# A change to a kernel

A Trainium2 kernel in raw Bass. Each change is traced through the code before it is run; then its result is given, and at the end why.

## The inputs

From the reference program:

~~~python
D_MODEL = 1024
BATCH = 1
SEQ = 512
DEPTH = 2
HEAD_DIM = 64
BLOCK = 128
DIFF_HEADS = 6
DIFF_QK_DIM = HEAD_DIM // 2
DIFF_V_DIM = HEAD_DIM
DIFF_WIDTH = DIFF_HEADS * DIFF_V_DIM
GMLP_GROUPS = 4
GMLP_GROUP_DIM = 64
GMLP_WIDTH = GMLP_GROUPS * GMLP_GROUP_DIM
CHUNK = 128
SWA_HEADS = 6
SWA_KV_HEADS = 2
SWA_GROUP = SWA_HEADS // SWA_KV_HEADS
SWA_WIDTH = SWA_HEADS * HEAD_DIM
WINDOW = 128
MIX_WIDTH = DIFF_WIDTH + GMLP_WIDTH + SWA_WIDTH
IN_SIZES = (DIFF_HEADS * 2 * DIFF_QK_DIM, DIFF_HEADS * 2 * DIFF_QK_DIM, DIFF_WIDTH,
            GMLP_WIDTH, GMLP_WIDTH,
            SWA_WIDTH, SWA_KV_HEADS * HEAD_DIM, SWA_KV_HEADS * HEAD_DIM)
IN_WIDTH = 384 + 384 + 384 + 256 + 256 + 384 + 128 + 128
D_FF = ((-(-8 * D_MODEL // 3) + 255) // 256) * 256
PLE_DIM = 256
N_ATTN_HEADS = DIFF_HEADS + SWA_HEADS
ALIBI_MAX_EXP = 8.0
EPS = 1e-6
NEG_INF = -1e30
RET_HEADS = 4
RET_DK = 128
RET_DV = 128
RET_CHUNK = 128
RET_THETA = 10000.0
DIL_HEADS = 8
DIL_DH = 64
def setup_inputs(seed=0):
    out = dict(first_inputs(seed))
    for name, value in second_inputs(seed + 1).items():
        if name != "x":
            out[name + "_2"] = value
    return out
def setup_inputs(seed=0):
    import zlib
    import numpy as np
    out = dict(_drawn_inputs(seed))
    spreads = {}
    factors = {'lam_q2': 6.723,
     'gmlp_ln_b': 4.587,
     'swa_sinks': 5.18,
     'g_ple_gate': 3.877,
     'ffn_pre_norm_2': 4.539,
     'gla_b_a_2': 5.654,
     'ffn_post_norm_2': 4.741}
    for name, (base, spread) in spreads.items():
        noise = np.random.default_rng([zlib.crc32(name.encode()), seed]).standard_normal(out[name].shape)
        drawn = base * np.exp(spread * noise) if base else spread * noise
        out[name] = __import__('jax').numpy.asarray(drawn.astype(out[name].dtype))
    for name, factor in factors.items():
        out[name] = (out[name] * factor).astype(out[name].dtype)
    return out
~~~

## The kernel

This version passes the check below. Parts that the changes do not touch are left out, as marked.

~~~python
import math
from contextlib import ExitStack
import numpy as np
import concourse.bass as bass
from concourse import mybir
F32 = mybir.dt.float32
F32R = mybir.dt.float32r
I32 = mybir.dt.int32
ACT = mybir.ActivationFunctionType
ALU = mybir.AluOpType
AX = mybir.AxisListType
P = 128
D = 1024
S = 512
KT = D // P
TB = S // P
EPS = 1e-6
NEG = -1e30
FT = 2816 // P
LAYERS = 2
RING = 4
# ... lines 22 to 28 left out
STAT, BCAST = 0, 1
LIN = (2, 3, 4, 5)
BACK = (2, 0, 3, 4, 5, 1, 6, 7)
# ... lines 32 to 39 stand in the diff
    s = np.exp2(-8.0 * k / 12)
    return s[6:], s[:6]
# ... lines 42 to 52 stand in the diff
class Linear:
    def __init__(self, n, u0, e0, m0, moving):
        self.n, self.u0, self.e0, self.m0, self.moving = n, u0, e0, m0, moving
def plan():
    u, e, m, out = 0, len(LIN), 0, {}
    for name, n, banks, moving in linears():
# ... lines 59 to 62 left out
    at, n = {}, 0
# ... lines 64 to 70 left out
        at[name] = n
# ... lines 72 to 77 left out
def program(nc, x_in, p_in, weights, cols_in, gmlp_in, dist_in, ident_in, rotary_in,
            ret_dil_in, gla_in, wa2_in, y_out):
    lin, UNITS = plan()
    col_at, NCOL = column_layout()
    with ExitStack() as ctx:
        def sb(name, shape, dt=F32):
            return ctx.enter_context(nc.sbuf_tensor(name, shape, dt))
        def sem(name):
            return ctx.enter_context(nc.semaphore(name))
        x = sb("x", [P, KT, S])
        mvh = sb("mvh", [P, KT, S], F32R)
        mvl = sb("mvl", [P, KT, S], F32R)
        big = sb("big", [P, 28, S])
# ... lines 91 to 98 left out
        ones = sb("ones", [P, P])
        rstd_b = sb("rstd_b", [P, S])
        diag = sb("diag", [P, TB, P])
        small = sb("small", [P, 320])
        g1, u1, s1 = scr[:, 0:2, :], scr[:, 2:4, :], scr[:, 4:6, :]
        sq = scr[:, 6:10, :]
# ... lines 105 to 124 left out
        var4, rstd4, neg_half = small[:, 128:132], small[:, 132:136], small[:, 136:137]
# ... lines 126 to 129 left out
        banks = [ctx.enter_context(nc.psum_tensor(f"bank{i}", [P, 512], F32)) for i in range(8)]
        x_loaded, p_loaded = [sem(f"x_loaded{i}") for i in range(4)], sem("p_loaded")
        cols_loaded = sem("cols_loaded")
        tables, consts = sem("tables"), sem("consts")
# ... lines 134 to 140 stand in the diff
        mv_hi, mv_lo = sem("mv_hi"), sem("mv_lo")
        x_ready = sem("x_ready")
        y_ready = sem("y_ready")
        ones_set = sem("ones_set")
        dve_chain, act_chain = sem("dve_chain"), sem("act_chain")
        sq_ready, sq_used, sums_done = sem("sq_ready"), sem("sq_used"), sem("sums_done")
        var_ready, rstd_done, bcast_done = sem("var_ready"), sem("rstd_done"), sem("bcast_done")
        y_scaled, y_taken = sem("y_scaled"), sem("y_taken")
# ... lines 149 to 151 left out
        gate_sig, z_ready = sem("gate_sig"), sem("z_ready")
# ... lines 153 to 180 left out
        def ge(eng, s, v):
            if not isinstance(v, int) or v > 0:
                eng.wait_ge(s, v)
# ... lines 184 to 214 left out
        def col(name, k=0, n=1):
            return cols[:, col_at[name] + k:col_at[name] + k + n]
# ... lines 217 to 291 left out
        B_DENSE = 13
# ... lines 293 to 320 left out
        NORM = {}
# ... lines 322 to 324 left out
        for l in range(LAYERS):
            for n in ("b_pre_in", "b_mix_in", "b_post_in"):
                NORM[f"{n}{l}"] = len(NORM)
        NORM["final"] = len(NORM)
# ... lines 329 to 343 stand in the diff
                        f"b_post_in{l}": f"b_mix{l}"})
        XIN = {k: XR[v] for k, v in XIN.items()}
# ... lines 346 to 379 left out
        def _(pool):
# ... lines 381 to 385 left out
            def splits(until):
                u0 = done[0]
                turns = (until - u0) // RING
                if turns:
                    with pool.Fori(0, turns) as t:
                        for j in range(RING):
                            split(t * RING + u0 + j, (u0 + j) % RING)
                for u in range(u0 + turns * RING, until):
                    split(u, u % RING)
                done[0] = until
# ... lines 396 to 448 left out
            def retention_units():
# ... lines 450 to 462 left out
                for h in range(RET_H):
                    at = slice(4 * h, 4 * h + 4)
                    pool.wait_ge(ret_var, h + 1)
# ... lines 466 to 494 stand in the diff
                    add_squares("a_in0", 2, 4)
                    splits(4)
                    add_squares("a_in0", 4, KT)
                    root("a_in0")
# ... lines 499 to 509 stand in the diff
                add_squares(f"a_ffn_out{l}", 0, KT - 1)
# ... lines 511 to 514 left out
                add_squares(gate, 2, 4)
# ... lines 516 to 526 stand in the diff
                up_to(name)
# ... lines 528 to 531 left out
        def _(act):
            chain = Chain(act, act_chain)
            def weight_hi(slot, loads):
                act.wait_ge(w_loaded[slot], loads)
                nc.scalar.activation(w_hi[:, slot, :], w_raw[:, slot, :], ACT.Copy).then_inc(w_hi_ready, 1)
            def after_unit(L, t, s):
                act.wait_ge(unit_done, t * RING + L.u0 + s + 1)
                loads = (L.u0 + s + RING) // RING + 1
                weight_hi((L.u0 + s) % RING, t * 16 + 16 * loads)
            def plain_units(L, beside=None):
# ... lines 542 to 544 left out
                unit_loop(act, 8, lambda t, s: after_unit(L, t, s))
# ... lines 546 to 554 stand in the diff
                    act.wait_ge(unit_done, up.u0 + n // 4 + 1)
                else:
                    act.wait_ge(ple_done, 6 * l + 3 * (n // 4) + n % 4 + 1)
                nc.scalar.activation(big[:, n, :], banks[LIN[n % 4]][:, :], ACT.Copy).then_inc(e_taken, 1)
            def moving_from_x(name, gain):
                L = lin[name]
                gate = name.startswith("a_gate")
                after_ffn = DOWN_BEFORE.get(name)
                if after_ffn is None:
                    ge(act, unit_done, L.u0 - 2 if gate else L.u0)
                for k in range(KT):
                    if gate and 1 <= k <= 4:
                        take_e(int(name[-1]), k + 3)
                    if gate and k in (1, 5):
                        after_unit(lin[f"a_ple_up{name[-1]}"], 0, k // 5)
                    if after_ffn and k == 3:
                        after_unit(lin[after_ffn], 0, FT - 1)
                    if name in XIN:
                        act.wait_ge(x_ready, XIN[name] + k + 1)
# ... lines 574 to 582 stand in the diff
                    after_unit(L, t, s)
                    if s % 2 == 0:
                        act.wait_ge(bank_free, t * RING + L.e0 + s + 1)
                        ring = (s // 2) % 2
                        nc.scalar.activation(s1[:, ring, :], g1[:, ring, :], ACT.Silu).then_inc(silu_done, 1)
# ... lines 588 to 788 left out
            def gla():
# ... lines 790 to 796 left out
                emit_gated(2 * LAYERS + TB + TB - 1, 0, 8, TB - 1)
# ... lines 798 to 804 stand in the diff
                for s in range(9):
# ... lines 806 to 811 left out
                for n in range(SLOTS):
# ... lines 813 to 828 stand in the diff
                act.wait_ge(p_lo, l + 1)
                for n in range(8):
                    if n < 7:
# ... lines 832 to 854 stand in the diff
                else:
# ... lines 856 to 873 left out
                ffn_in(f"b_post_in{l}")
# ... lines 875 to 895 stand in the diff
            def enter(name, gain, update=None):
                L = lin[name]
                for k in range(KT + 1):
                    if update is not None and k < KT:
                        update(k)
                    if k:
                        dve.wait_ge(mv_hi, L.m0 + k)
                        nc.vector.scalar_tensor_tensor(out=mvl[:, k - 1, :], in0=x[:, k - 1, :],
# ... lines 904 to 929 stand in the diff
                        dve.wait_ge(out_done, 7 * ffn_no(name) + k + 1)
                    else:
                        dve.wait_ge(unit_done, lin[name].u0 + FT)
                    nc.vector.scalar_tensor_tensor(out=x[:, k, :], in0=banks[BACK[k]][:, :], scalar=0.5,
                                                   in1=x[:, k, :], op0=ALU.mult, op1=ALU.add).then_inc(x_ready, 1)
                return update
            def add_mix(L):
                def update(k):
                    dve.wait_ge(unit_done, L.u0 + k + 1)
                    nc.vector.tensor_tensor(x[:, k, :], banks[BACK[k]][:, :], x[:, k, :],
                                            ALU.add).then_inc(x_ready, 1)
# ... lines 941 to 1318 left out
            def gla(m0):
# ... lines 1320 to 1345 left out
                gated_low(TB - 1, m0, scr[:, 8:10, :])
# ... lines 1347 to 1355 stand in the diff
                        lam(l)
                    evacuate(l, s)
                for n in range(SLOTS):
# ... lines 1359 to 1371 stand in the diff
                dve.wait_ge(y_taken, 8 * (l + 1))
# ... lines 1373 to 1391 stand in the diff
                if l == 0:
                    rstd_ready("b_mix_in0")
                    nc.vector.tensor_copy(rstd_b[:, :], banks[BCAST][:, :]).then_inc(rstd_spread, 1)
# ... lines 1395 to 1408 left out
                update = add_down(f"b_post_out{l}")
# ... lines 1410 to 1412 left out
            for k in range(KT):
                nc.vector.scalar_tensor_tensor(out=y[:, k, :], in0=x[:, k, :], scalar=col("final", k),
                                               in1=banks[BCAST][:, :], op0=ALU.mult,
# ... lines 1416 to 1426 stand in the diff
                def body(t, s):
                    slot = (L.u0 + s) % RING
                    pe.wait_ge(w_lo_ready, t * RING + L.u0 + s + 1)
                    bank = banks[BACK[s] if name in back else LIN[s % 4]]
                    if name not in back:
                        pe.wait_ge(bank_free, t * RING + L.e0 + s - 3)
                    for k in range(8):
# ... lines 1434 to 1471 stand in the diff
                        pe.wait_ge(w_lo_ready, L.u0 + k + 1)
                        pe.wait_ge(bank_free, L.e0 + k - 3)
                        if name.startswith("a_gate"):
                            pe.wait_ge(e_taken, 8 * int(name[-1]) + 5 + k)
                        for i in range(k + 1):
                            of_x(k, i)
# ... lines 1478 to 1484 stand in the diff
                    if j == 2:
                        spread(name)
                if L.n == 2 * FT:
                    rest(L, body, RING, 1)
                    s = L.n - 1
                    pe.wait_ge(w_lo_ready, L.u0 + s + 1)
                    pe.wait_ge(bank_free, L.e0 + s - 3)
                    for i in range(KT):
                        k = (hidden_slot(name) + i) % KT
                        last = three(banks[LIN[s % 4]], (L.u0 + s) % RING, k, k, i == 0, i == KT - 1)
                        if i == 3:
# ... lines 1496 to 1507 stand in the diff
                    body(0, i)
# ... lines 1509 to 1513 left out
            def from_cat(name):
                L, body = wide(name)
                pe.wait_ge(mv_lo, L.m0 + L.moving)
# ... lines 1517 to 1816 left out
            def partial(l, i, k0, k1):
                out = lin[f"a_out{l}"]
                if k0 == 0:
                    pe.wait_ge(w_lo_ready, out.u0 + i + 1)
                    if i < 2:
                        pe.wait_ge(bank_free, lin[f"a_in{l}"].e0 + 17 + i)
                for k in range(k0, k1):
                    if i == 0 and k < 5:
                        pe.wait_ge(mv_lo, moved(l, ("d0", "d1", "d2", "g0", "g1")[k]) + 1)
                    last = three(banks[BACK_A[i]], (out.u0 + i) % RING, k, k, k == 0, k == KT - 1)
                if k1 == KT:
                    last.then_inc(unit_done, 1)
            def attention_tail(l):
# ... lines 1830 to 1840 left out
                pe.wait_ge(mv_lo, moved(l, "w2") + 1)
                transpose_out(w_block(l, TB - 1), [banks[MISC]], 3, onorm[:, 1:2, :])
                partial(l, 3, 0, 5)
# ... lines 1844 to 1851 stand in the diff
                    last = nc.tensor.transpose(dst[m // 4][:, (m % 4) * P:(m % 4 + 1) * P],
# ... lines 1853 to 1865 left out
            def values_beside(l, s):
                if s in (7, 8):
                    pe.wait_ge(bank_free, lin[f"a_in{l}"].e0 + s)
                    transpose_value(f"a{l}", s - 7, banks[4 + s - 7])
# ... lines 1870 to 1907 left out
            def gla():
                pe.wait_ge(kt_copied, GLA_H)
                pe.wait_ge(gsc_masked, GLA_H)
                for b in range(TB + 1):
# ... lines 1912 to 1939 left out
                    if b:
                        r = b - 1
                        transpose_out(GLA_BLOCK0 + r, [banks[4 + 2 * (r % 2)], banks[5 + 2 * (r % 2)]], 8,
# ... lines 1943 to 1957 stand in the diff
                sum_squares(f"a_ffn_out{l}")
                ple_tile(l, 3)
                pe.wait_ge(y_taken, 8 * l + BACK.index(BCAST) + 1)
# ... lines 1961 to 1971 stand in the diff
                    for n in range(DIL_GROUPS + RET_SLOTS):
# ... lines 1973 to 1977 left out
                else:
                    from_x("b_mix_in1", beside_gla)
                    pe.wait_ge(bank_free, lin["b_mix_in1"].e0 + lin["b_mix_in1"].n)
# ... lines 1981 to 2027 left out
    at, n = column_layout()
# ... lines 2029 to 2107 left out
~~~

## The check

Each version is built for the chip and then run in the instruction-level simulator with its race detector on. The run must end, and the outputs must be finite and agree with the reference within bounds. A version can fail by a data race, a semaphore race, a deadlock, NaN or inf, wrong values, a read of memory that it has not written, or a refusal by the build. The simulator fills memory that was never written with NaN and refuses most reads of bytes that still belong to an earlier tile. The race detector takes semaphore waits and drains, with what follows from them, as order. Queue order serves between TensorE's matmuls and transposes, except in the row-tile case below; on another engine it does not order a compute instruction's write after an earlier compute instruction's read, whatever the distance. It also counts as data races, when nothing orders them, two engines on one PSUM bank and 32-partition quadrant, reads included; two matmuls from different row tiles of one tiling mode into one bank and quadrant; and two Pool instructions in which different Q7 cores both read or both write the same 16 partitions, the cores being counted from each operand's start partition. A wait on an engine's compute instruction covers its earlier compute instructions. Most reads of SBUF or PSUM bytes last written under another tensor's name are refused, padding included.

## Change 1, to the kernel above

~~~diff
--- before.py
+++ after.py
@@ -32,8 +32,10 @@
 SCORE = (0, 1, 6, 7)
 OUT, MISC = 5, 7
 OUT_B, MISC_B = 7, 1
-BACK_A = (2, 3, 0, 1, 4, 5, 6, 7)
+BACK_A = (2, 3, 0, 1, 4, 5, 6, 7, 2, 3, 4)
 A_TILES = tuple(range(9)) + (11, 12, 13, 14, 15, 16, 17, 9, 10)
+HALF = (slice(0, S // 2), slice(S // 2, S))
+SPLIT_FROM = 5
 B_TILES = tuple(range(24, 28)) + tuple(range(16, 24)) + tuple(range(16))
 def slopes():
     k = np.arange(1, 13, dtype=np.float32)
@@ -42,11 +44,11 @@
 def linears():
     out = []
     for l in range(LAYERS):
-        out += [(f"a_in{l}", 18, 18, 8), (f"a_out{l}", 8, 0, 9), (f"a_ffn_in{l}", 2 * FT, 2 * FT, 8),
-                (f"a_ffn_out{l}", FT, 0, FT), (f"a_ple_up{l}", 2, 0, 0), (f"a_gate{l}", 8, 8, 8)]
+        out += [(f"a_in{l}", 18, 18, 16 if l else 8), (f"a_out{l}", 8, 0, 9), (f"a_ffn_in{l}", 2 * FT, 2 * FT, 16),
+                (f"a_ffn_out{l}", FT, 0, FT), (f"a_ple_up{l}", 2, 0, 0), (f"a_gate{l}", 8, 11, 8)]
     for l in range(LAYERS):
         n, cat = ((28, 8), (25, 4))[l]
-        out += [(f"b_pre_in{l}", 2 * FT, 2 * FT, 8), (f"b_pre_out{l}", FT, 0, FT),
+        out += [(f"b_pre_in{l}", 2 * FT, 2 * FT, 8 if l else 16), (f"b_pre_out{l}", FT, 0, FT),
                 (f"b_mix_in{l}", n, n, 8), (f"b_mix_out{l}", 8, 0, cat),
                 (f"b_post_in{l}", 2 * FT, 2 * FT, 8), (f"b_post_out{l}", FT, 0, FT)]
     return out
@@ -134,7 +136,7 @@
         out_stored = sem("out_stored")
         w_loaded = [sem(f"w_loaded{i}") for i in range(RING)]
         w_hi_ready, w_lo_ready = sem("w_hi_ready"), sem("w_lo_ready")
-        unit_done = sem("unit_done")
+        unit_done, half_done = sem("unit_done"), sem("half_done")
         mv_free = sem("mv_free")
         out_done = sem("out_done")
         bank_free = sem("bank_free")
@@ -329,15 +331,40 @@
         DIRECT = {"final": 5}
         for l in range(LAYERS):
             DIRECT.update({f"a_out{l}": KT - 1, f"a_ffn_out{l}": KT - 1, f"a_ple{l}": KT - 1})
-        SUMS, n_sums = {}, 0
+        SPLIT_POST = [f"{n}{l}" for l in range(LAYERS) for n in ("a_out", "a_ple")]
+        SPLIT_PRE = ["a_ffn_in0", "a_in1", "a_ffn_in1", "b_pre_in0"]
+        SQUARES, SQ, USED, STEP, SUMS, n_sq, n_used, n_step, n_sums = {}, {}, {}, {}, {}, 0, 0, 0, 0
         for n in NORM:
-            if n not in DIRECT:
-                n_sums += 1
-            SUMS[n] = n_sums
-        XR = {}
+            if n in SPLIT_POST:
+                parts = [(k, None) for k in range(SPLIT_FROM)] + [(k, h) for h in (0, 1) for k in range(SPLIT_FROM, KT)]
+            elif n in SPLIT_PRE:
+                parts = [(k, h) for h in (0, 1) for k in range(KT)]
+            else:
+                parts = [(k, None) for k in range(KT)]
+            SQUARES[n], SQ[n], USED[n], STEP[n], SUMS[n] = parts, n_sq, n_used, n_step, n_sums
+            n_sq += len(parts)
+            n_used += len(parts) - (2 if n in SPLIT_POST else 0)
+            n_step += 2 if n in SPLIT_POST else 1
+            n_sums += 2 if n in SPLIT_POST else n not in DIRECT
+        def part(half):
+            return slice(0, S) if half is None else HALF[half]
+        def blocks(half):
+            return range(TB) if half is None else range(2 * half, 2 * half + 2)
+        def used(name, i):
+            return USED[name] + i - (name in SPLIT_POST and i > KT - 1)
+        def sq_at(name, i):
+            k, half = SQUARES[name][i]
+            return sq[:, k % 4, part(half)]
+        def last_square(name, half):
+            return SQUARES[name].index((KT - 1, half))
+        GATE_ITEMS = SQUARES["a_ple0"]
+        def half_before(l, name):
+            return 6 * l + (3 if name == "a_gate" else 0)
+        XR, n_xr = {}, 0
         for n in [f"a_{k}{l}" for l in range(LAYERS) for k in ("mix", "ffn", "ple")] + [
                 f"b_{k}{l}" for l in range(LAYERS) for k in ("pre", "mix", "post")]:
-            XR[n] = 8 * len(XR)
+            XR[n] = n_xr
+            n_xr += 16 if n[0] == "a" and n[2] in "mp" else 8
         XIN = {"a_in1": "a_ple0", "b_pre_in0": "a_ple1", "b_pre_in1": "b_post0"}
         for l in range(LAYERS):
             XIN.update({f"a_ffn_in{l}": f"a_mix{l}", f"a_gate{l}": f"a_ffn{l}", f"b_mix_in{l}": f"b_pre{l}",
@@ -466,29 +493,46 @@
                     nc.gpsimd.tensor_tensor(sm_y[:, at], ret_vars[:, at], neg_half.broadcast_to([P, TB]),
                                             ALU.pow).then_inc(ret_rstd, 1)
             acc = diag[:, :, :].rearrange("p a b -> p (a b)")
-            def add_squares(name, k0, k1):
-                n = NORM[name]
-                for k in range(max(k0, 1), k1):
-                    pool.wait_ge(sq_ready, 8 * n + k + 1)
+            def add_squares(name, i0, i1):
+                base = SQ[name]
+                for i in range(i0, i1):
+                    k, half = SQUARES[name][i]
+                    at = acc[:, part(half)]
+                    if k == 0:
+                        continue
+                    pool.wait_ge(sq_ready, base + i + 1)
                     if k == 1:
-                        nc.gpsimd.tensor_tensor(acc, sq[:, 0, :], sq[:, 1, :], ALU.add).then_inc(sq_used, 2)
+                        nc.gpsimd.tensor_tensor(at, sq_at(name, i - 1), sq_at(name, i), ALU.add).then_inc(sq_used, 2)
                     else:
-                        pool.wait_ge(sq_used, 8 * n + k)
-                        nc.gpsimd.tensor_tensor(acc, acc, sq[:, k % 4, :], ALU.add).then_inc(sq_used, 1)
-            def root(name):
-                n = NORM[name]
-                pool.wait_ge(var_ready, n + 1)
+                        pool.wait_ge(sq_used, used(name, i))
+                        nc.gpsimd.tensor_tensor(at, at, sq_at(name, i), ALU.add).then_inc(sq_used, 1)
+            def root(name, half=None):
+                n = STEP[name]
+                at = slice(0, TB) if half is None else slice(2 * half, 2 * half + 2)
+                pool.wait_ge(var_ready, n + 1 + (half or 0))
                 ge(pool, bcast_done, n)
-                nc.gpsimd.tensor_tensor(rstd4, var4, neg_half.broadcast_to([P, TB]), ALU.pow).then_inc(rstd_done, 1)
+                nc.gpsimd.tensor_tensor(rstd4[:, at], var4[:, at], neg_half.broadcast_to([P, at.stop - at.start]),
+                                        ALU.pow).then_inc(rstd_done, 1)
+            def second_half(name, following):
+                u0, post = lin[following].u0, SPLIT_FROM
+                add_squares(name, post - 1, post + 2)
+                root(name, 0)
+                splits(u0 + 2)
+                add_squares(name, post + 3, post + 4)
+                splits(u0 + 3)
+                add_squares(name, post + 4, post + 5)
+                splits(u0 + 4)
+                add_squares(following, 0, 4)
+                root(name, 1)
+                add_squares(following, 4, 16)
+                root(following)
             def up_to(name):
                 splits(lin[name].u0 + RING)
                 add_squares(name, 0, KT)
                 root(name)
             for l in range(LAYERS):
                 a, out = lin[f"a_in{l}"], lin[f"a_out{l}"]
-                if l:
-                    up_to("a_in1")
-                else:
+                if l == 0:
                     splits(2)
                     add_squares("a_in0", 0, 2)
                     splits(3)
@@ -499,11 +543,10 @@
                 splits(a.u0 + 9 + RING)
                 for n in range(max(UNIT_SLOT.values()) + 1):
                     attention_slot(l, n)
-                for k in range(KT - 1):
+                for k in range(SPLIT_FROM):
                     splits(out.u0 + RING + k + 1)
-                    add_squares(f"a_out{l}", k, k + 1)
-                root(f"a_out{l}")
-                up_to(f"a_ffn_in{l}")
+                    add_squares(f"a_out{l}", k, min(k + 1, SPLIT_FROM - 1))
+                second_half(f"a_out{l}", f"a_ffn_in{l}")
                 gate = f"a_gate{l}"
                 u0 = lin[gate].u0
                 splits(u0 + 1)
@@ -516,11 +559,11 @@
                 splits(u0 + 4)
                 add_squares(gate, 4, KT)
                 root(gate)
-                for k in range(KT):
+                for k in range(SPLIT_FROM):
                     splits(u0 + RING + k)
-                    add_squares(f"a_ple{l}", k - 1, k)
-                root(f"a_ple{l}")
-            up_to("b_pre_in0")
+                    add_squares(f"a_ple{l}", max(k - 1, 0), k)
+                splits(u0 + RING + SPLIT_FROM)
+                second_half(f"a_ple{l}", "b_pre_in0" if l else "a_in1")
             up_to("b_mix_in0")
             retention_units()
             for name in ("b_post_in0", "b_pre_in1", "b_mix_in1", "b_post_in1"):
@@ -546,9 +589,14 @@
                 for s in range(8, L.n):
                     after_unit(L, 0, s)
                     beside(s)
-            def square(norm, k, src):
-                ge(act, sq_used, 8 * norm + k - 3)
-                nc.scalar.activation(sq[:, k % 4, :], src, ACT.Square).then_inc(sq_ready, 1)
+            def square(name, i, src):
+                if name in SPLIT_POST:
+                    ge(act, sq_used, USED[name] + min(i - 3, RING))
+                elif name not in SPLIT_PRE:
+                    ge(act, sq_used, USED[name] + i - 3)
+                elif i % KT >= RING:
+                    act.wait_ge(sq_used, USED[name] + i - 3)
+                nc.scalar.activation(sq_at(name, i), src, ACT.Square).then_inc(sq_ready, 1)
             def take_e(l, n):
                 up = lin[f"a_ple_up{l}"]
                 if n % 4 == 3:
@@ -574,9 +622,32 @@
                     else:
                         act.wait_ge(x_loaded[k // 2], 16)
                     nc.scalar.activation(mvh[:, k, :], x[:, k, :], ACT.Copy, scale=col(gain, k)).then_inc(mv_hi, 1)
-                    square(NORM[name], k, x[:, k, :])
+                    square(name, k, x[:, k, :])
                     if name == "a_in0" and k in (0, 2, 4):
                         weight_hi(k // 2 + 1, 16)
+            def move(name, gain, i):
+                k, half = SQUARES[name][i]
+                act.wait_ge(x_ready, XIN[name] + i + 1)
+                nc.scalar.activation(mvh[:, k, part(half)], x[:, k, part(half)], ACT.Copy,
+                                     scale=col(gain, k)).then_inc(mv_hi, 1)
+            def square_x(name, i):
+                k, half = SQUARES[name][i]
+                square(name, i, x[:, k, part(half)])
+            def second_half(L, taken, following, gain):
+                i = SPLIT_FROM
+                taken(i + 3)
+                after_unit(L, 0, i)
+                taken(i + 4)
+                move(following, gain, 0)
+                after_unit(L, 0, i + 1)
+                square_x(following, 0)
+                move(following, gain, 1)
+                square_x(following, 1)
+                taken(i + 5)
+                after_unit(L, 0, i + 2)
+                for i in range(2, 16):
+                    move(following, gain, i)
+                    square_x(following, i)
             def ffn_in(name):
                 L, f0 = lin[name], FFN[name]
                 def body(t, s):
@@ -798,7 +869,8 @@
             weight_hi(0, 16)
             act.wait_ge(cols_loaded, 16)
             for l in range(LAYERS):
-                moving_from_x(f"a_in{l}", f"a_pre{l}")
+                if l == 0:
+                    moving_from_x("a_in0", "a_pre0")
                 act.dma_start(tab[:, 1280:2560], dist_in).then_inc(tables, 16)
                 act.dma_start(tab[:, 0:1280], gmlp_in[l]).then_inc(tables, 16)
                 L = lin[f"a_in{l}"]
@@ -813,16 +885,22 @@
                     attention_slot(l, n)
                 window_high(l, TB - 1)
                 L = lin[f"a_out{l}"]
-                for i in range(8):
-                    if i < 7:
-                        after_unit(L, 0, i)
+                def out_taken(i):
+                    k, half = SQUARES[f"a_out{l}"][i]
+                    if half == 0:
+                        act.wait_ge(half_done, half_before(l, "a_out") + k - SPLIT_FROM + 1)
                     else:
-                        act.wait_ge(unit_done, L.u0 + 8)
-                    square(NORM[f"a_out{l}"], i, banks[BACK_A[i]][:, :])
-                    nc.scalar.activation(y[:, i, :], banks[BACK_A[i]][:, :], ACT.Copy,
-                                         scale=col(f"a_post{l}", i)).then_inc(y_scaled, 1)
-                after_unit(L, 0, 7)
-                moving_from_x(f"a_ffn_in{l}", f"a_pre_ffn{l}")
+                        act.wait_ge(unit_done, L.u0 + k + 1)
+                    src = banks[BACK_A[i]][:, part(half)]
+                    square(f"a_out{l}", i, src)
+                    nc.scalar.activation(y[:, k, part(half)], src, ACT.Copy,
+                                         scale=col(f"a_post{l}", k)).then_inc(y_scaled, 1)
+                for i in range(SPLIT_FROM):
+                    after_unit(L, 0, i)
+                    out_taken(i)
+                for i in range(SPLIT_FROM, KT):
+                    out_taken(i)
+                second_half(L, out_taken, f"a_ffn_in{l}", f"a_pre_ffn{l}")
                 act.dma_start(y[:, 0:2, :], p_in[l]).then_inc(p_loaded, 16)
                 ffn_in(f"a_ffn_in{l}")
                 ffn_out(f"a_ffn_out{l}", f"a_ffn_in{l}")
@@ -832,23 +910,37 @@
                         act.wait_ge(out_done, 7 * ffn_no(f"a_ffn_out{l}") + n + 1)
                     else:
                         act.wait_ge(unit_done, lin[f"a_ffn_out{l}"].u0 + FT)
-                    square(NORM[f"a_ffn_out{l}"], n, banks[BACK[n]][:, :])
+                    square(f"a_ffn_out{l}", n, banks[BACK[n]][:, :])
                 after_unit(lin[f"a_ffn_out{l}"], 0, FT - 1)
                 for n in range(4):
                     take_e(l, n)
                 moving_from_x(f"a_gate{l}", f"a_gate{l}")
                 L = lin[f"a_gate{l}"]
-                for i in range(8):
-                    after_unit(L, 0, i)
+                def sigmoid(i):
+                    at = part(GATE_ITEMS[i][1])
                     act.wait_ge(bank_free, L.e0 + i + 1)
-                    nc.scalar.activation(s1[:, i % 2, :], g1[:, i % 2, :], ACT.Sigmoid).then_inc(gate_sig, 1)
+                    nc.scalar.activation(s1[:, i % 2, at], g1[:, i % 2, at], ACT.Sigmoid).then_inc(gate_sig, 1)
+                def z_taken(i):
+                    k, half = GATE_ITEMS[i]
+                    act.wait_ge(z_ready, 11 * l + i + 1)
+                    square(f"a_ple{l}", i, y[:, k, part(half)])
+                def gate_taken(i):
+                    sigmoid(i)
+                    z_taken(i)
+                for i in range(KT):
+                    if i < SPLIT_FROM:
+                        after_unit(L, 0, i)
+                    sigmoid(i)
                     if i:
-                        act.wait_ge(z_ready, 8 * l + i)
-                        square(NORM[f"a_ple{l}"], i - 1, y[:, i - 1, :])
-                act.wait_ge(z_ready, 8 * l + 8)
-                square(NORM[f"a_ple{l}"], 7, y[:, 7, :])
+                        z_taken(i - 1)
+                z_taken(KT - 1)
+                if l:
+                    second_half(L, gate_taken, "b_pre_in0", "b_pre0")
+                else:
+                    second_half(L, gate_taken, "a_in1", "a_pre1")
             for l in range(LAYERS):
-                moving_from_x(f"b_pre_in{l}", f"b_pre{l}")
+                if l:
+                    moving_from_x("b_pre_in1", "b_pre1")
                 if l == 0:
                     act.dma_start(tab[:, :], ret_dil_in).then_inc(tables, 16)
                     act.dma_start(y[:, 0:4, :], rotary_in).then_inc(tables, 16)
@@ -875,21 +967,25 @@
                 ffn_out(f"b_post_out{l}", f"b_post_in{l}", tail=4 if l else 0)
             for k in range(KT):
                 act.wait_ge(x_ready, XR["b_post1"] + k + 1)
-                square(NORM["final"], k, x[:, k, :])
+                square("final", k, x[:, k, :])
         @block.vector
         def _(dve):
             chain = Chain(dve, dve_chain)
             def rsqrt(out, src, scale, n):
                 inverse_root(nc.vector, chain, out, src, scale, sm_x[:, 0:n], sm_t[:, 0:n])
-            def variance(name):
-                if name in DIRECT:
-                    dve.wait_ge(sq_used, 8 * (NORM[name] + 1))
+            def variance(name, half=None):
+                if half is None and name in DIRECT:
+                    dve.wait_ge(sq_used, USED[name] + KT)
                 else:
-                    dve.wait_ge(sums_done, SUMS[name])
-                nc.vector.tensor_scalar(var4, banks[STAT][:, 0:TB], 1.0 / D, EPS, ALU.mult, ALU.add).then_inc(var_ready, 1)
+                    dve.wait_ge(sums_done, SUMS[name] + 1 + (half or 0))
+                at = slice(0, TB) if half is None else slice(2 * half, 2 * half + 2)
+                nc.vector.tensor_scalar(var4[:, at], banks[STAT][:, at], 1.0 / D, EPS, ALU.mult,
+                                        ALU.add).then_inc(var_ready, 1)
+            def spread_ready(name, half=None):
+                dve.wait_ge(bcast_done, STEP[name] + 1 + (half or 0))
             def rstd_ready(name):
                 variance(name)
-                dve.wait_ge(bcast_done, NORM[name] + 1)
+                spread_ready(name)
             def rstd(name):
                 rstd_ready(name)
                 chain(nc.vector.tensor_copy(rstd_b[:, :], banks[BCAST][:, :]))
@@ -904,26 +1000,47 @@
                                                        scalar=col(gain, k - 1), in1=mvh[:, k - 1, :].bitcast(F32),
                                                        op0=ALU.mult, op1=ALU.subtract).then_inc(mv_lo, 1)
             def post(name, gain=None):
-                def scaled_to_bank(k):
-                    out = banks[6 + k % 2][:, :]
-                    if gain is None:
-                        last = nc.vector.tensor_tensor(out, y[:, k, :], banks[BCAST][:, :], ALU.mult)
-                    else:
-                        last = nc.vector.scalar_tensor_tensor(out=out, in0=y[:, k, :], scalar=col(gain, k),
-                                                              in1=banks[BCAST][:, :], op0=ALU.mult, op1=ALU.mult)
-                    last.then_inc(dve_chain, 1)
-                    chain.n += 1
-                def update(k):
+                def update(k, half=None):
+                    at, h0 = part(half), KT * (half or 0)
+                    def scaled_to_bank(k):
+                        out, rstd = banks[6 + k % 2][:, at], banks[STAT if half else BCAST][:, at]
+                        if gain is None:
+                            last = nc.vector.tensor_tensor(out, y[:, k, at], rstd, ALU.mult)
+                        else:
+                            last = nc.vector.scalar_tensor_tensor(out=out, in0=y[:, k, at], scalar=col(gain, k),
+                                                                  in1=rstd, op0=ALU.mult, op1=ALU.mult)
+                        last.then_inc(dve_chain, 1)
+                        chain.n += 1
                     if k == 0:
                         scaled_to_bank(0)
                     own = chain.n
                     if k + 1 < KT:
                         if k:
-                            dve.wait_ge(x_ready, XR[name] + k)
+                            dve.wait_ge(x_ready, XR[name] + h0 + k)
                         scaled_to_bank(k + 1)
                     dve.wait_ge(dve_chain, own)
-                    nc.vector.tensor_tensor(x[:, k, :], banks[6 + k % 2][:, :], x[:, k, :], ALU.add).then_inc(x_ready, 1)
+                    nc.vector.tensor_tensor(x[:, k, at], banks[6 + k % 2][:, at], x[:, k, at],
+                                            ALU.add).then_inc(x_ready, 1)
                 return update
+            def enter_halves(name, gain, norm, update, beside):
+                L = lin[name]
+                def low(k, half):
+                    at = part(half)
+                    dve.wait_ge(mv_hi, L.m0 + KT * half + k + 1)
+                    nc.vector.scalar_tensor_tensor(out=mvl[:, k, at], in0=x[:, k, at], scalar=col(gain, k),
+                                                   in1=mvh[:, k, at].bitcast(F32), op0=ALU.mult,
+                                                   op1=ALU.subtract).then_inc(mv_lo, 1)
+                for half in range(2):
+                    spread_ready(norm, half)
+                    for k in range(KT + 1):
+                        if k < KT:
+                            update(k, half)
+                            if half == 0:
+                                beside(k)
+                        if k:
+                            low(k - 1, half)
+                        if half == 0 and k == 5:
+                            variance(norm, 1)
             def add_down(name):
                 def update(k):
                     if k < 7:
@@ -1347,9 +1464,9 @@
             nc.vector.memset(ones[:, :], 1.0).then_inc(ones_set, 1)
             chain(nc.vector.memset(small[:, :], 0.0))
             nc.vector.memset(neg_half, -0.5).then_inc(bank_free, len(LIN))
-            update = None
             for l in range(LAYERS):
-                enter(f"a_in{l}", f"a_pre{l}", update)
+                if l == 0:
+                    enter("a_in0", "a_pre0")
                 rstd(f"a_in{l}")
                 for s in range(9):
                     if s == 5:
@@ -1359,13 +1476,17 @@
                     attention_slot(l, n)
                 window_normalised(l, TB - 1)
                 window_low(l, TB - 1)
-                rstd_ready(f"a_out{l}")
-                dve.wait_ge(y_scaled, 8 * (l + 1))
-                enter(f"a_ffn_in{l}", f"a_pre_ffn{l}", post(f"a_mix{l}"))
+                variance(f"a_out{l}", 0)
+                dve.wait_ge(y_scaled, 11 * l + 8)
+                mixed = post(f"a_mix{l}")
+                def second_taken(k):
+                    if k == 5:
+                        dve.wait_ge(y_scaled, 11 * (l + 1))
+                enter_halves(f"a_ffn_in{l}", f"a_pre_ffn{l}", f"a_out{l}", mixed, second_taken)
                 rstd(f"a_ffn_in{l}")
                 ffn_out(f"a_ffn_out{l}", ffn_in(f"a_ffn_in{l}"))
                 for n in range(KT):
-                    dve.wait_ge(sq_ready, 8 * NORM[f"a_ffn_out{l}"] + n + 1)
+                    dve.wait_ge(sq_ready, SQ[f"a_ffn_out{l}"] + n + 1)
                     nc.vector.tensor_scalar(y[:, n, :], banks[BACK[n]][:, :], col(f"a_post_ffn{l}", n), None,
                                             ALU.mult).then_inc(y_taken, 1)
                 rstd_ready(f"a_ffn_out{l}")
@@ -1373,19 +1494,45 @@
                 enter(f"a_gate{l}", f"a_gate{l}", post(f"a_ffn{l}"))
                 rstd(f"a_gate{l}")
                 L = lin[f"a_gate{l}"]
-                for i in range(9):
-                    if i < 8:
-                        dve.wait_ge(unit_done, L.u0 + i + 1)
-                        nc.vector.tensor_tensor(g1[:, i % 2, :], banks[LIN[i % 4]][:, :], rstd_b[:, :],
-                                                ALU.mult).then_inc(bank_free, 1)
+                def gate_taken(i):
+                    k, half = GATE_ITEMS[i]
+                    if half == 0:
+                        dve.wait_ge(half_done, half_before(l, "a_gate") + k - SPLIT_FROM + 1)
+                    else:
+                        dve.wait_ge(unit_done, L.u0 + k + 1)
+                    at = part(half)
+                    nc.vector.tensor_tensor(g1[:, i % 2, at], banks[LIN[i % 4]][:, at], rstd_b[:, at],
+                                            ALU.mult).then_inc(bank_free, 1)
+                def gated(i):
+                    k, half = GATE_ITEMS[i]
+                    at = part(half)
+                    dve.wait_ge(gate_sig, 11 * l + i + 1)
+                    nc.vector.tensor_tensor(y[:, k, at], s1[:, i % 2, at], big[:, k, at],
+                                            ALU.mult).then_inc(z_ready, 1)
+                for i in range(KT):
+                    gate_taken(i)
                     if i:
-                        dve.wait_ge(gate_sig, 8 * l + i)
-                        nc.vector.tensor_tensor(y[:, i - 1, :], s1[:, (i - 1) % 2, :], big[:, i - 1, :],
-                                                ALU.mult).then_inc(z_ready, 1)
-                rstd_ready(f"a_ple{l}")
-                update = post(f"a_ple{l}", f"a_ple{l}")
+                        gated(i - 1)
+                gated(KT - 1)
+                gate_taken(8)
+                variance(f"a_ple{l}", 0)
+                gated(8)
+                gate_taken(9)
+                def second_taken(k):
+                    if k == 0:
+                        gated(9)
+                    if k == 1:
+                        gate_taken(10)
+                    if k == 2:
+                        gated(10)
+                if l:
+                    enter_halves("b_pre_in0", "b_pre0", "a_ple1", post("a_ple1", "a_ple1"), second_taken)
+                else:
+                    enter_halves("a_in1", "a_pre1", "a_ple0", post("a_ple0", "a_ple0"), second_taken)
+            update = None
             for l in range(LAYERS):
-                enter(f"b_pre_in{l}", f"b_pre{l}", update)
+                if l:
+                    enter("b_pre_in1", "b_pre1", update)
                 rstd(f"b_pre_in{l}")
                 ffn_out(f"b_pre_out{l}", ffn_in(f"b_pre_in{l}"))
                 enter(f"b_mix_in{l}", f"b_mix{l}", add_down(f"b_pre_out{l}"))
@@ -1416,11 +1563,12 @@
                                                op1=ALU.mult).then_inc(y_ready, 1)
         @block.tensor
         def _(pe):
-            def three(bank, slot, tile, k, first, last):
+            def three(bank, slot, tile, k, first, last, half=None):
                 hi, lo = w_hi[:, slot, tile * P:(tile + 1) * P], w_lo[:, slot, tile * P:(tile + 1) * P]
-                nc.tensor.matmul(bank[:, :], hi, mvh[:, k, :], start=first, stop=False)
-                nc.tensor.matmul(bank[:, :], hi, mvl[:, k, :], start=False, stop=False)
-                return nc.tensor.matmul(bank[:, :], lo, mvh[:, k, :], start=False, stop=last)
+                at = part(half)
+                nc.tensor.matmul(bank[:, at], hi, mvh[:, k, at], start=first, stop=False)
+                nc.tensor.matmul(bank[:, at], hi, mvl[:, k, at], start=False, stop=False)
+                return nc.tensor.matmul(bank[:, at], lo, mvh[:, k, at], start=False, stop=last)
             def wide(name):
                 L = lin[name]
                 back = [f"b_mix_out{l}" for l in range(LAYERS)]
@@ -1434,38 +1582,71 @@
                         last = three(bank, slot, k, k, k == 0, k == 7)
                     last.then_inc(unit_done, 1)
                 return L, body
-            def sum_squares(name):
-                n = NORM[name]
+            def sum_squares(name, half=None):
+                base, bs = SQ[name], blocks(half)
                 first = DIRECT.get(name, KT)
-                pe.wait_ge(sq_used, 8 * n + first)
-                for b in range(TB):
-                    last = nc.tensor.matmul(banks[STAT][:, b:b + 1], diag[:, b, :], ones[:, 0:1], start=(b == 0),
+                end = last_square(name, half) + 1 if half is not None else len(SQUARES[name])
+                pe.wait_ge(sq_used, used(name, end - (KT - first)))
+                for b in bs:
+                    last = nc.tensor.matmul(banks[STAT][:, b:b + 1], diag[:, b, :], ones[:, 0:1], start=(b == bs[0]),
                                             stop=(first == KT), skip_group_check=True)
-                for k in range(first, KT):
-                    pe.wait_ge(sq_ready, 8 * n + k + 1)
-                    for b in range(TB):
-                        last = nc.tensor.matmul(banks[STAT][:, b:b + 1], sq[:, k % 4, b * P:(b + 1) * P], ones[:, 0:1],
-                                                start=False, stop=(k == KT - 1), skip_group_check=True)
-                if first == KT:
+                for i in range(end - (KT - first), end):
+                    pe.wait_ge(sq_ready, base + i + 1)
+                    for j, b in enumerate(bs):
+                        last = nc.tensor.matmul(banks[STAT][:, b:b + 1], sq_at(name, i)[:, j * P:(j + 1) * P],
+                                                ones[:, 0:1], start=False, stop=(i == end - 1), skip_group_check=True)
+                if first == KT or half is not None:
                     last.then_inc(sums_done, 1)
                 else:
                     last.then_inc(sq_used, KT - first)
-            def spread(name):
+            def spread(name, half=None):
                 if NORM[name] == 0:
                     pe.wait_ge(consts, 16)
-                pe.wait_ge(rstd_done, NORM[name] + 1)
-                for b in range(TB):
-                    last = nc.tensor.matmul(banks[BCAST][:, b * P:(b + 1) * P], rstd4[:, b:b + 1].broadcast_to([P, P]),
+                pe.wait_ge(rstd_done, STEP[name] + 1 + (half or 0))
+                for b in blocks(half):
+                    last = nc.tensor.matmul(banks[STAT if half else BCAST][:, b * P:(b + 1) * P], rstd4[:, b:b + 1].broadcast_to([P, P]),
                                             ident[:, :], start=True, stop=True)
                 last.then_inc(bcast_done, 1)
-            def from_x(name, beside=None, units=None):
+            def halves(norm, product):
+                for half in range(2):
+                    for i in range(SPLIT_FROM, KT):
+                        for k in range(KT):
+                            last = product(i, k, half)
+                            if half and i == SPLIT_FROM + 1 and k == 4:
+                                spread(norm, 0)
+                        last.then_inc(unit_done if half else half_done, 1)
+                        if half and i == SPLIT_FROM:
+                            if norm.startswith("a_out"):
+                                pe.wait_ge(y_scaled, 11 * int(norm[-1]) + BACK_A.index(BCAST) + 1)
+                            sum_squares(norm, 0)
+            def from_x(name, beside=None, units=None, after=None):
                 L, body = wide(name)
+                half, m0 = None, L.m0
                 def of_x(j, k):
-                    last = three(banks[LIN[j]], (L.u0 + j) % RING, k, k, k == 0, k == KT - 1)
-                    if k == KT - 1:
+                    last = three(banks[LIN[j]], (L.u0 + j) % RING, k, k, k == 0, k == KT - 1, half)
+                    if k == KT - 1 and half != 0:
                         last.then_inc(unit_done, 1)
+                if name in SPLIT_PRE:
+                    half = 0
+                    for k in range(KT):
+                        pe.wait_ge(mv_lo, m0 + k + 1)
+                        for j in range(min(k, RING)):
+                            of_x(j, k)
+                        if k < RING:
+                            pe.wait_ge(w_lo_ready, L.u0 + k + 1)
+                            if after.startswith("a_ple"):
+                                pe.wait_ge(bank_free, L.e0 - 2 + min(k, 2))
+                            else:
+                                pe.wait_ge(y_scaled, 11 * int(after[-1]) + 9 + min(k, 2))
+                            for i in range(k + 1):
+                                of_x(k, i)
+                        if k == 3:
+                            sum_squares(after, 1)
+                        if k == 5:
+                            spread(after, 1)
+                    half, m0 = 1, m0 + KT
                 for k in range(KT - 3):
-                    pe.wait_ge(mv_lo, L.m0 + k + 1)
+                    pe.wait_ge(mv_lo, m0 + k + 1)
                     for j in range(min(k, RING)):
                         of_x(j, k)
                     if k < RING:
@@ -1478,7 +1659,7 @@
                 for j in range(RING):
                     for k in range(KT - 3, KT):
                         if j == 0:
-                            pe.wait_ge(mv_lo, L.m0 + k + 1)
+                            pe.wait_ge(mv_lo, m0 + k + 1)
                         of_x(j, k)
                     if j == 0:
                         sum_squares(name)
@@ -1496,12 +1677,13 @@
                             last.then_inc(mv_free, 1)
                     last.then_inc(unit_done, 1)
                     return
-                if beside is None:
+                if beside is None and units is None:
                     rest(L, body, RING)
                     return
                 for s in range(RING, units or L.n):
                     body(0, s)
-                    beside(s)
+                    if beside is not None:
+                        beside(s)
             def rest(L, body, done, tail=0):
                 head = (L.n - tail - done) % RING
                 for i in range(done, done + head):
@@ -1844,8 +2026,26 @@
                 pe.wait_ge(mv_lo, moved(l, "w3") + 1)
                 for i in range(RING):
                     partial(l, i, 5, KT)
-                for i in range(RING, KT):
-                    partial(l, i, 0, KT)
+                partial(l, RING, 0, KT)
+                out = lin[f"a_out{l}"]
+                def product(i, k, half):
+                    if k == 0 and half == 0:
+                        pe.wait_ge(w_lo_ready, out.u0 + i + 1)
+                    n = i + 3 * half
+                    if k == 0 and half:
+                        pe.wait_ge(y_scaled, 11 * l + BACK_A.index(BACK_A[n]) + 1)
+                    return three(banks[BACK_A[n]], (out.u0 + i) % RING, k, k, k == 0, k == KT - 1, half)
+                halves(f"a_out{l}", product)
+            def gate_units(l):
+                L = lin[f"a_gate{l}"]
+                def product(i, k, half):
+                    if k == 0 and half == 0:
+                        pe.wait_ge(w_lo_ready, L.u0 + i + 1)
+                    n = i + 3 * half
+                    if k == 0:
+                        pe.wait_ge(bank_free, L.e0 + n - 3)
+                    return three(banks[LIN[n % 4]], (L.u0 + i) % RING, k, k, k == 0, k == KT - 1, half)
+                halves(f"a_ple{l}", product)
             def transpose_out(block_n, dst, tiles, src):
                 pe.wait_ge(onorm_ready, block_n + 1)
                 for m in range(tiles):
@@ -1943,15 +2143,11 @@
                                       scr[:, 4 + 2 * (r % 2):6 + 2 * (r % 2), :])
             pe.wait_ge(ones_set, 1)
             for l in range(LAYERS):
-                from_x(f"a_in{l}", lambda s: values_beside(l, s), 9)
+                from_x(f"a_in{l}", lambda s: values_beside(l, s), 9, "a_ple0" if l else None)
                 for n in range(SLOTS):
                     attention_slot(l, n)
                 attention_tail(l)
-                pe.wait_ge(y_scaled, 8 * l + BACK_A.index(STAT) + 1)
-                sum_squares(f"a_out{l}")
-                pe.wait_ge(y_scaled, 8 * l + BACK_A.index(BCAST) + 1)
-                spread(f"a_out{l}")
-                from_x(f"a_ffn_in{l}")
+                from_x(f"a_ffn_in{l}", after=f"a_out{l}")
                 down(f"a_ffn_out{l}")
                 for n in range(3):
                     ple_tile(l, n)
@@ -1961,11 +2157,10 @@
                 spread(f"a_ffn_out{l}")
                 for n in range(4, 8):
                     ple_tile(l, n)
-                from_x(f"a_gate{l}")
-                sum_squares(f"a_ple{l}")
-                spread(f"a_ple{l}")
+                from_x(f"a_gate{l}", units=SPLIT_FROM)
+                gate_units(l)
             for l in range(LAYERS):
-                from_x(f"b_pre_in{l}")
+                from_x(f"b_pre_in{l}", after=None if l else "a_ple1")
                 down(f"b_pre_out{l}")
                 if l == 0:
                     from_x("b_mix_in0", beside_mixer, B_DENSE)
~~~

### Trace

1. Hunks in order.
- `BACK_A` grows to 11 entries; `HALF`, `SPLIT_FROM = 5` are new.
- `linears()`: 16 moving counts for `a_in1`, `a_ffn_in*`, `b_pre_in0`; 11 evacuations for `a_gate*`.
- Semaphore `half_done` is new.
- Tables `SQUARES`, `SQ`, `USED`, `STEP`, `SUMS`, `XR` replace multiples of 8.
- Pool: `add_squares`, `root`, `second_half` over column halves of `acc`, `var4`, `rstd4`.
- ACT: `square`, `move`, `second_half`, `out_taken`, gate items (`sq`, `mvh`, `y`, `s1`).
- DVE: `variance`, `post`, `enter_halves`, gate items (banks 0, 1, 6, 7, `g1`, `mvl`).
- PE: `three`, `sum_squares`, `spread`, `halves`, the half phase of `from_x`, `gate_units`.

2. Item tables. A split post norm has items 0..4 full, 5..7 = tiles 5..7 half 0, 8..10 = the same tiles half 1. A split pre norm has 16 items. Pool gives 2 at k=1 and 1 for every other added item: for `a_out`, items 0..6 give 7, items 8 and 9 give 9; items 7 and 10 go direct to PE. `n_used += len(parts) - 2` = 9 agrees. A pre norm gives 8 + 8 = 16. `used(name, 8)` = USED+7 after item 6, `used(name, 10)` = USED+9 after item 9. Both match.

3. PSUM banks of `a_out`. Items use banks 2,3,0,1,4,5,6,7,2,3,4. Does PE overwrite a bank ACT still reads? Half 1 waits `11 * l + BACK_A.index(BACK_A[n]) + 1`: bank 2 waits 1, bank 3 waits 2, bank 4 waits 5. The copy follows the square on ACT, so both readers are covered. Half 0 is in banks 5, 6, 7, so no bank holds PE writing one half while ACT reads the other. `sum_squares(norm, 0)` waits y_scaled 11l+4, covering banks 0 (item 2) and 1 (item 3).

4. The first half's root. `sum_squares(a_out, 0)`: end = 8, waits sq_used USED+7, reads diag blocks 0 and 1, then item 7 at sq_ready base+8. `variance(.., 0)` reads `STAT[:, 0:2]`; Pool `root(name, 0)` writes `rstd4[:, 0:2]`; PE `spread(norm, 0)` at half 1, i=6, k=4 writes bank 1 columns 0:256. ACT supplies item 7 after half_done 3, all before PE's wait. No cycle.

5. Order of squares on ACT. `second_half` issues items 8, 9, then `square_x(following, 0)`, `square_x(following, 1)`, then item 10. The increments are therefore base+9, +10, +11 (following 0), +12 (following 1), +13 (item 10). PE waits for item 10 with `sq_ready, base + i + 1` = base+11, which following item 0 already satisfies. Does PE read `sq[:, 3, 256:512]` early? `sum_squares(after, 1)` stands at k == 3 behind `pe.wait_ge(mv_lo, m0 + 4)`. That comes from `low(3, 0)`, which waited `mv_hi` m0+4, from `move(following, gain, 3)`, issued on ACT after `taken(i + 5)`. A wait on a compute instruction covers that engine's earlier compute instructions, so item 10 is ordered before the read. Pool's wait for following item 1 is SQ+2 = base+13, beyond its real +12; from item 2 on the count agrees.

6. Reuse of `sq`. Post item 7 (slot 3) waits USED+min(4,4), so item 3 is used; items 8..10 write half 1 of slots 1..3, whose full items 1..3 are covered by 4. Pre items 0..3 have no wait of their own; `move` waits x_ready first, which follows `spread(norm, 0)` and hence Pool's items 4..6 and PE's item 7. Pre items 8..11 stand behind `spread(norm, 1)`, hence PE's read of item 10. Item 12 waits USED+9; Pool gives 10 after item 9. These hold.

7. `acc`. Following items 0..3 write columns 0:256 after `root(name, 0)`, so after PE read blocks 0 and 1. Columns 256:512 are first written by following item 9, after `root(name, 1)`, which waits var_ready from the DVE read after sums_done. The matmuls over blocks 2 and 3 are finished by then.

8. Deadlock in the overlapped stretch. DVE at k=4 does low(3); PE at k=3 then sums; DVE at k=5 does `low(4)` and `variance(norm, 1)`; PE at k=5 needs low(5), which DVE does at k=6 after the variance. low(2) needs move(2), after `taken(10)`, which needs unit_done +8; PE reaches that before any mv_lo wait. Pool does following items 0..3 before `root(name, 1)`, bringing sq_used to USED+4, enough for ACT items 4..7. No loop of waits.

9. Gate path. DVE: gated(7), gate_taken(8), variance, gated(8), gate_taken(9), then in `second_taken` gated(9) at k=0, gate_taken(10) at 1, gated(10) at 2. ACT z_taken(9) needs gated(9), which needs sigmoid(9), issued just before; move(0) and move(1) need update(0) and update(1), both ahead of DVE's waits on them. gated(10) precedes low(1), and low(1) needs only move(1), issued before item 10. PE item 9 (bank 3) waits bank_free e0+6, which covers item 5. `from_x("a_in1")` waits e0-2, e0-1, e0 for banks 2, 3, 4: gate items 8, 9, 10, with e0 advanced by 11. Correct.

10. STAT as second broadcast bank. `spread(after, 1)` writes bank 0 columns 256:512 after rstd_done, thus after DVE's read of `STAT[:, 2:4]`; DVE is meanwhile reading bank 1. The next PE write to bank 0, `sum_squares(name)`, needs all 16 squares, whose last follows x_ready 16, so DVE has finished with bank 0. The start flag at b=2 clears the bank's written bits; the Trainium skill's PSUM page says only bits, not data, and columns 0:2 are already consumed. Column 3 is overwritten first, then accumulated. Right.

11. Half groups in LIN banks. Half 0 runs k=0..7 fully before half 1's first start=True on columns 256:512, so no open group loses its bits. For `a_ffn_in` the waits 9, 10, 11, 11 on y_scaled cover banks 2, 3, 4, 5.

12. Moving operands and `y`. ACT writes `mvh[:, 0, 0:256]` while PE reads columns 256:512 of the preceding product; all half-0 products precede the spread in PE order. Half 1 is overwritten only after `spread(after, 1)`, behind the whole product. DVE reads `y` half 1 of tiles 5..7 after y_scaled 11(l+1) at k=5, or through squares that waited z_ready 11. The DMA into `y[:, 0:2, :]` follows ACT's wait on x_ready 16.

13. Banks 6 and 7. `scaled_to_bank(k+1)` waits x_ready XR+h0+k, so the add of k-1 has read its bank. For `a_out`, DVE waits y_scaled 11l+8 before writing banks ACT read as items 6 and 7. At half 1, k=0 writes columns not used by half 0's reads.

14. Counters. XR advances 16 for a_mix and a_ple, 8 otherwise; STEP and SUMS advance 2 on split posts; half_done is 3 per split group, 6 per layer. Weight units 5..7 increment unit_done only after half 1, so slots stay until then. Left-out lines such as `moved` could hold stale literal counts; the printed lines do not show one.

15. Weighing. No printed line yields a race, cycle or wrong count. The riskiest new access is PE's read of `sq` item 10 under a sq_ready count reached two increments early; `pe.wait_ge(mv_lo, m0 + k + 1)` at k=3 closes it. The forecast is a pass, the remaining doubt lying in unseen lines.

Verdict before the run: it passes the check (chance of passing: 82 in 100).

### Result

The version passed the check. It also gave the right result on a Trainium2 chip.

## Why change 1 passed

A near version failed with a data race:

~~~text
PsumBankConflict: PSUM bank conflict (core 0): PE WRITE(bank5) and the earlier Activation READ(bank5) both use PSUM bank 5, partitions 0-31, and nothing orders them: the earlier instruction is Activation instruction #213 and engine PE is only synchronized with Activation instructions through #206.
Prior Instruction I-2037 : ACT Activation out=[dt.float32@y_set+2560:[[4096, 128], [1, 256]]] in=[dt.float32@bank5_set:[[512, 128], [1, 256]], 0, dt.float32@cols_set+21:[[428, 128], [1, 1]], 0] func=ActivationFunctionType.Copy  update:S[y_scaled]++1
[cut]
~~~

From that version to this one (the hunks that bear on the fault; 13 others are left out):

~~~diff
--- before.py
+++ after.py
@@ -33,5 +33,5 @@
 OUT, MISC = 5, 7
 OUT_B, MISC_B = 7, 1
-BACK_A = (2, 3, 0, 1, 4, 5, 6, 7)
+BACK_A = (2, 3, 0, 1, 4, 5, 6, 7, 2, 3, 4)
 A_TILES = tuple(range(9)) + (11, 12, 13, 14, 15, 16, 17, 9, 10)
 HALF = (slice(0, S // 2), slice(S // 2, S))
@@ -886,5 +892,5 @@
                     else:
                         act.wait_ge(unit_done, L.u0 + k + 1)
-                    src = banks[BACK_A[k]][:, part(half)]
+                    src = banks[BACK_A[i]][:, part(half)]
                     square(f"a_out{l}", i, src)
                     nc.scalar.activation(y[:, k, part(half)], src, ACT.Copy,
@@ -2023,8 +2032,9 @@
                     if k == 0 and half == 0:
                         pe.wait_ge(w_lo_ready, out.u0 + i + 1)
-                    if half and i == SPLIT_FROM and k == KT - 1:
-                        pe.wait_ge(y_scaled, 11 * l + BACK_A.index(BCAST) + 1)
-                    return three(banks[BACK_A[i]], (out.u0 + i) % RING, k, k, k == 0, k == KT - 1, half)
-                halves(f"a_out{l}", f"a_out{l}", product)
+                    n = i + 3 * half
+                    if k == 0 and half:
+                        pe.wait_ge(y_scaled, 11 * l + BACK_A.index(BACK_A[n]) + 1)
+                    return three(banks[BACK_A[n]], (out.u0 + i) % RING, k, k, k == 0, k == KT - 1, half)
+                halves(f"a_out{l}", product)
             def gate_units(l):
                 L = lin[f"a_gate{l}"]
~~~

The easiest place to break is `a_out`'s second half. Units 5..7 run twice, and ACT may still be evacuating half 0 when PE starts half 1.

In the near version both halves of unit 5 used `banks[BACK_A[i]]`, bank 5. The message's ACT instruction writes `y_set+2560` with 256 columns: 2560 = 5·512, so it is the Copy of tile 5, half 0. PE's partner is not named; it is likely the half-1 product of unit 5. That fits "only synchronized … through #206". Counting back two instructions per item plus one weight copy, #206 is likely the copy made in `after_unit(L, 0, 3)`, reached through PE's `w_lo_ready` wait for unit 7. Nothing there waited for tile 5's evacuation. The halves use different columns, but the check's stated rule forbids two engines unordered on one bank and quadrant; the PSUM skill page says collisions follow bank × quadrant, not address.

Here `n = i + 3 * half` puts half 1 in banks 2, 3, 4, behind `pe.wait_ge(y_scaled, 11 * l + BACK_A.index(BACK_A[n]) + 1)`: values 1, 2, 5 above 11·l. ACT reads the same banks through `BACK_A[i]`. The old kernel gave each of the eight units its own bank.

The trace in hindsight. The forecast was right. Step 3 decided it: half 0 in banks 5, 6, 7, half 1 in banks 2, 3, 4, with waits 1, 2, 5; this is what the near version lacked. Step 15 ranked the early `sq_ready` count as riskiest instead; step 5's count (item 10 raises base+13, PE waits base+11) recounts correctly, and the `mv_lo` wait at k=3 orders it. That count assumes the following norm comes next in `NORM`, whose filling is partly left out. Step 14 left stale literals in hidden lines open; the pass settles that doubt for the check, and the chip run gave the right result.

To carry over. When one matmul output is split into column halves so that evacuation overlaps compute, check that the second half goes to another PSUM bank, or waits for the first half's reader: disjoint columns of one bank and quadrant still conflict.
